# A change to a kernel

A Trainium2 kernel in raw Bass. Each change is traced through the code before it is run; then its result is given, and at the end why.

## The inputs

From the reference program:

~~~python
D_MODEL = 1024
BATCH = 1
SEQ = 128
DEPTH = 2
DEC_BATCH = 1
DEC_SEQ = 256
PAST_LEN = 128
GRID_W = 64
N_Q_HEADS = 8
N_KV_HEADS = 2
GQA_GROUP = N_Q_HEADS // N_KV_HEADS
HEAD_DIM = 64
AXIS_DIM = HEAD_DIM // 2
ATTN_WIDTH = N_Q_HEADS * HEAD_DIM
KV_WIDTH = N_KV_HEADS * HEAD_DIM
ROPE_THETA = 10000.0
Q_BLOCK = 128
HGRN_HEADS = 4
HGRN_K = 128
HGRN_V = 128
HGRN_WIDTH = HGRN_HEADS * HGRN_K
HGRN_CHUNK = 64
N_EXPERTS = 16
N_GROUPS = 4
EXPERTS_PER_GROUP = N_EXPERTS // N_GROUPS
TOP_K = 2
D_FF = 512
EPS = 1e-6
IN_WIDTHS = (ATTN_WIDTH, KV_WIDTH, KV_WIDTH, HGRN_WIDTH, HGRN_WIDTH, HGRN_WIDTH, HGRN_WIDTH, HGRN_WIDTH, D_MODEL, D_MODEL)
IN_COLS = ATTN_WIDTH + 2 * KV_WIDTH + 5 * HGRN_WIDTH + 2 * D_MODEL
kernel_name = 'hybrid_gqa_hgrn2_moe_diffusion_step'
F32 = jnp.float32
_drawn_inputs = setup_inputs
def setup_inputs(seed: int = 0) -> dict:
    key = jax.random.key(seed)
    ks = jax.random.split(key, 32)
    def nrm(k, shape, scale=1.0):
        return jax.random.normal(k, shape, F32) * scale
    return {
        'x_prompt': nrm(ks[0], (BATCH, SEQ, D_MODEL)),
        'x_sample': nrm(ks[1], (DEC_BATCH, DEC_SEQ, D_MODEL)),
        'cache_k': nrm(ks[2], (DEC_BATCH, DEPTH, N_KV_HEADS, PAST_LEN, HEAD_DIM)),
        'cache_v': nrm(ks[3], (DEC_BATCH, DEPTH, N_KV_HEADS, PAST_LEN, HEAD_DIM)),
        'state_fwd': nrm(ks[4], (DEC_BATCH, DEPTH, HGRN_HEADS, HGRN_K, HGRN_V), 0.5),
        'state_bwd': nrm(ks[5], (DEC_BATCH, DEPTH, HGRN_HEADS, HGRN_K, HGRN_V), 0.5),
        'c': nrm(ks[6], (DEC_BATCH, D_MODEL)),
        'c_ctx': nrm(ks[7], (D_MODEL,)),
        'norm1_w': 1.0 + nrm(ks[8], (DEPTH, D_MODEL), 0.02),
        'norm2_w': 1.0 + nrm(ks[9], (DEPTH, D_MODEL), 0.02),
        'w_mod': nrm(ks[10], (DEPTH, D_MODEL, 6 * D_MODEL), 0.5 * D_MODEL ** -0.5),
        'b_mod': nrm(ks[11], (DEPTH, 6 * D_MODEL), 0.02),
        'w_in': nrm(ks[12], (DEPTH, D_MODEL, IN_COLS), D_MODEL ** -0.5),
        'q_norm_w': 1.0 + nrm(ks[13], (DEPTH, HEAD_DIM), 0.02),
        'k_norm_w': 1.0 + nrm(ks[14], (DEPTH, HEAD_DIM), 0.02),
        'hgrn_lb_fwd': 1.0 + nrm(ks[15], (DEPTH, HGRN_WIDTH), 0.1),
        'hgrn_lb_bwd': 1.0 + nrm(ks[16], (DEPTH, HGRN_WIDTH), 0.1),
        'hgrn_norm_w': 1.0 + nrm(ks[17], (DEPTH, HGRN_V), 0.02),
        'w_br_attn': nrm(ks[18], (DEPTH, ATTN_WIDTH, D_MODEL), ATTN_WIDTH ** -0.5),
        'w_br_hgrn': nrm(ks[19], (DEPTH, HGRN_WIDTH, D_MODEL), HGRN_WIDTH ** -0.5),
        'w_out': nrm(ks[20], (DEPTH, D_MODEL, D_MODEL), D_MODEL ** -0.5),
        'w_router': nrm(ks[21], (D_MODEL, N_EXPERTS), D_MODEL ** -0.5),
        'b_router': nrm(ks[22], (N_EXPERTS,), 0.01),
        'w_exp_gate': nrm(ks[23], (DEPTH, N_EXPERTS, D_MODEL, D_FF), D_MODEL ** -0.5),
        'w_exp_up': nrm(ks[24], (DEPTH, N_EXPERTS, D_MODEL, D_FF), D_MODEL ** -0.5),
        'w_exp_down': nrm(ks[25], (DEPTH, N_EXPERTS, D_FF, D_MODEL), D_FF ** -0.5),
    }
def setup_inputs(seed=0):
    import zlib
    import numpy as np
    out = dict(_drawn_inputs(seed))
    spreads = {}
    factors = {'cache_k': 3.142,
     'state_fwd': 8.0,
     'state_bwd': 8.0,
     'norm1_w': 2.798,
     'q_norm_w': 8.0,
     'k_norm_w': 2.86,
     'hgrn_norm_w': 4.239}
    for name, (base, spread) in spreads.items():
        noise = np.random.default_rng([zlib.crc32(name.encode()), seed]).standard_normal(out[name].shape)
        drawn = base * np.exp(spread * noise) if base else spread * noise
        out[name] = __import__('jax').numpy.asarray(drawn.astype(out[name].dtype))
    for name, factor in factors.items():
        out[name] = (out[name] * factor).astype(out[name].dtype)
    return out
~~~

## The kernel

This version passes the check below. Parts that the changes do not touch are left out, as marked.

~~~python
from contextlib import ExitStack
import numpy as np
import concourse.bass as bass
from concourse import mybir
F32 = mybir.dt.float32
I32 = mybir.dt.int32
U8 = mybir.dt.uint8
ALU = mybir.AluOpType
ACT = mybir.ActivationFunctionType
AX = mybir.AxisListType
P = 128
D = 1024
KC = D // P
NT = 3
TOK = NT * P
DEPTH = 2
# ... lines 17 to 19 left out
NE, NG, EPG = 16, 4, 4
FF = 512
BLK = 64
EPS = 1e-6
GRID_W = 64
ROPE_THETA = 10000.0
MAX_EXTRA = 12
# ... lines 27 to 34 stand in the diff
MOD_LEV = 8
COL_MODS = [0, 1, 2, 3, 12, 13, 14, 15]
ROW_MODS = [m for m in range(DEPTH * MODS) if m not in COL_MODS]
# ... lines 38 to 46 left out
MIX_UNITS = [mix_units(L) for L in range(DEPTH)]
# ... lines 48 to 86 left out
UNIT_SLOT = [unit_slots(L)[0] for L in range(DEPTH)]
SLOT_LOADS = [[UNIT_SLOT[L].count(s) for s in range(9)] for L in range(DEPTH)]
EXPERT_LOADS = [6] * 3 + [5] * 6
FIRST_EXPERTS = [[4, 5] + sorted(range(MIX_SLOTS), key=lambda s: unit_slots(L)[1][s]) for L in range(DEPTH)]
# ... lines 91 to 94 left out
                                     + [("i", t) for t in range(NT)] + [("g", 0), ("g", 1)])}
NLEV = 7
LEV_STEPS = NLEV + 1
# ... lines 98 to 104 stand in the diff
C_ID, C_TRI, C_ONE, C_IOTA, C_E64, C_OB, C_BEFORE, C_COS, C_SIN, C_SEL = 0, 128, 256, 384, 448, 464, 480, 496, 624, 752
NCONST = 784
def shape_constants():
    c = np.zeros((P, NCONST), np.float32)
# ... lines 109 to 111 left out
    c[:, C_IOTA:C_IOTA + BLK] = np.arange(BLK)
    c[:, C_E64:C_E64 + NE] = BLK * np.arange(NE)
    c[:, C_OB:C_OB + NE] = (NE - 1) * BLK - BLK * np.arange(NE)
# ... lines 115 to 133 left out
def build(nc, a, o):
# ... lines 135 to 137 left out
    y_scr = nc.dram_tensor("y_scr", [YROWS, D], F32, kind="Internal").ap()
    x_scr = nc.dram_tensor("x_scr", [XROWS, D], F32, kind="Internal").ap()
    with ExitStack() as ctx:
        def sb(name, shape, dt=F32):
            return ctx.enter_context(nc.sbuf_tensor(name, shape, dt))
        def sem(name):
            return ctx.enter_context(nc.semaphore(name))
        ring = sb("ring", [P, 6, 4096])
        xs = sb("xs", [P, NT, D])
        rows_nw = sb("rows_nw", [P, (NT + 1) * D])
        hT_gen = sb("hT_gen", [P, KC * TOK + 9240])
        modb = sb("modb", [P, 3, 2, D])
# ... lines 150 to 152 left out
        gen = hT_gen[:, KC * TOK:KC * TOK + 9240]
# ... lines 154 to 176 left out
        wgt = sb("wgt", [P, 2, NT])
        nov = sb("nov", [1, NE], I32)
# ... lines 179 to 181 left out
        iota = const[:, C_IOTA:C_IOTA + BLK]
        S = ring[:, 4:6, :].rearrange("p a b -> p (a b)")
# ... lines 184 to 194 left out
        MB = modb[:, 0:2].rearrange("p a b c -> p (a b c)")
# ... lines 196 to 200 left out
        qh = gen[:, 0:1536]
        kg = [gen[:, 1536:3072], gen[:, 3072:4608]]
        Cflat = [gen[:, 4608:6156], gen[:, 6156:7704]]
        Cs = [c.rearrange("p (s t) -> p s t", s=SEG) for c in Cflat]
        v_rows = gen[:, 7704:9240].rearrange("p (t c) -> p t c", t=NT)
# ... lines 206 to 210 left out
        mergedS = gen[:, 4608:4608 + KC * TOK].rearrange("p (j t) -> p j t", j=KC)
        gs = gen[:, 2560:3328].rearrange("p (b t) -> p b t", b=2)
        wo_tmp = gen[:, 3328:4352].rearrange("p (b c) -> p b c", b=2)
        weights = [ring[:, s, :] for s in range(6)] + [MB, hT_gen[:, 0:4096], rows_nw[:, :]]
        off = [4096 - KC * TOK]
        def g(n):
            off[0] += n
# ... lines 218 to 223 stand in the diff
        gsil, actb = g(256), g(256)
        aT = g(256).rearrange("p (k s) -> p k s", k=4)
        ysb = [g(512) for _ in range(3)]
# ... lines 227 to 229 left out
        posm = g(NT * NE).rearrange("p (t e) -> p t e", t=NT)
        rlog = y_o[:, 0:TOK]
        sc, sel, rank, top, oh0, oh1, selm, pos, t48, idxa = [g(NT * NE) for _ in range(10)]
# ... lines 233 to 240 stand in the diff
        pX = [ctx.enter_context(nc.psum_tensor(f"pX{i}", [P, 512], F32)) for i in range(4)]
        bank = [pG[0][:, :], pG[1][:, :], pS[:, 0, :], pS[:, 1, :]] + [x[:, :] for x in pX]
        landed = [sem(f"landed{s}") for s in range(9)]
# ... lines 244 to 260 left out
        y_scaled = sem("y_scaled")
        mods_in = sem("mods_in")
        gate_in = sem("gate_in")
# ... lines 264 to 331 left out
        e_gather = sem("e_gather")
        e_xT01 = sem("e_xT01")
        x_zero = sem("x_zero")
        x_put = sem("x_put")
        x_got = [sem(f"x_got{b}") for b in range(3)]
# ... lines 337 to 339 left out
        e_xT = sem("e_xT")
        e_gate = sem("e_gate")
        e_up = sem("e_up")
        e_silu = sem("e_silu")
        e_act = sem("e_act")
        e_aTp = sem("e_aTp")
        e_aT = sem("e_aT")
        e_down = sem("e_down")
        e_y = sem("e_y")
        e_ydma = [sem(f"e_ydma{b}") for b in range(3)]
        v_pe = sem("v_pe")
        v_dve = sem("v_dve")
        v_act = sem("v_act")
        v_gate = sem("v_gate")
# ... lines 354 to 359 stand in the diff
        out_done = sem("out_done")
        block = ctx.enter_context(nc.Block())
        def loads_before(L, s):
# ... lines 363 to 367 left out
        def landed_e(L, s, p):
            return 16 * (loads_before(L, s) + SLOT_LOADS[L][s]) + (p + 1) * 16
# ... lines 370 to 393 left out
        def bc(ap, shape, axis):
            return ap.unsqueeze(axis).broadcast_to(shape)
        @block.sync
        def _(sp):
# ... lines 398 to 406 left out
            def unit(L, name):
# ... lines 408 to 423 left out
                sp.dma_start(dst, src).then_inc(landed[s], 16)
            def expert(L, e, s0, part):
# ... lines 426 to 431 left out
                return sp.dma_start(dst, src).then_inc(landed[s0 + part], 16)
            def count_further(e):
                sp.reg_add(ov, ov, sp.value_load(nov[0:1, bass.ds(e, 1)], min_val=0, max_val=5))
            def further_done(e, gate_and_up=False):
                count_further(e)
                sp.wait_ge(v_pe, sp.snap(ov) * 4 + (V0 - 2 if gate_and_up else V0))
            for L in range(DEPTH):
                for n, name in enumerate(MIX_UNITS[L]):
                    if n >= MIX_SLOTS:
                        sp.wait_ge(group, gno(L, last_group(MIX_UNITS[L][held_before(L, n)])) + 1)
                    elif L > 0:
                        if n == 0:
                            sp.wait_ge(e_down, L * NE - 2)
                            further_done(NE - 3)
                        if n == 1:
                            sp.wait_ge(e_down, L * NE)
                            count_further(NE - 2)
                            further_done(NE - 1)
                            sp.wait_ge(yg_in[NT - 1], 32 * L)
                    unit(L, name)
                    if (L, name) == (0, ("ff", 0)):
                        sp.wait_ge(zeroed, 1)
# ... lines 454 to 459 stand in the diff
                        sp.dma_start(x_scr[XROWS - BLK:XROWS, :].rearrange("p (a c) -> p a c", a=4),
                                     bc(zeros[0:BLK, :], [BLK, 4, 256], 1)).then_inc(x_zero, 16)
                for slot in FIRST_EXPERTS[L]:
# ... lines 463 to 465 left out
                    elif slot == MIX_SLOTS:
                        sp.wait_ge(o_T, NT * (L + 1))
                        if L == 0:
                            for s in (*e_ydma[0:2], v_dma):
                                sp.wait_ge(s, Y0)
                            sp.wait_ge(x_zero, X0)
# ... lines 472 to 477 left out
                sp.wait_ge(e_gather, 2 * (L + 1))
                sp.wait_ge(x_put, 16 * 2 * NT * (L + 1))
                if L > 0:
                    sp.wait_ge(y_all, L)
                    sp.wait_ge(e_xTp, NLOAD * L)
                for row, dst, s in ((NE, xrow_o, xo_first), *((e, xrow[e % 3], x_got[e % 3]) for e in (2, 3, 4))):
                    for hf in range(2):
                        sp.dma_start(dst[BLK * hf:BLK * (hf + 1), :],
                                     x_scr[row * BLK:(row + 1) * BLK, 512 * hf:512 * (hf + 1)]).then_inc(s, 16)
                expert(L, 2, 6, 2)
                def behind(p, c):
                    n, e, s0 = p * 3 + c, p * 3 + (c + 3), 3 * (c % 3)
                    sp.wait_ge(e_gate, p * 3 + (L * NE + c + 1))
                    further_done(n, gate_and_up=True)
                    expert(L, e, s0, 0)
                    sp.wait_ge(e_up, p * 3 + (L * NE + c + 1))
                    expert(L, e, s0, 1)
                    sp.wait_ge(e_down, p * 3 + (L * NE + c + 1))
                    sp.wait_ge(v_pe, sp.snap(ov) * 4 + V0)
# ... lines 497 to 501 left out
            sp.wait_ge(x_done, NT * (DEPTH - 1) + 1)
            sp.dma_start(y_prompt[0], xs[:, 0, :]).then_inc(out_done, 16)
            for t in range(1, NT):
                sp.wait_ge(x_done, NT * (DEPTH - 1) + t + 1)
                sp.dma_start(y_sample[0, (t - 1) * P:t * P, :], xs[:, t, :]).then_inc(out_done, 16)
            sp.wait_ge(out_done, 16 * NT)
            sp.wait_ge(st_stored, 16 * 2 * DEPTH)
            sp.wait_ge(kv_stored, 16 * 2 * DEPTH)
        @block.gpsimd
        def _(pool):
            own = [0]
            def link(ins):
                own[0] += 1
                ins.then_inc(pool_own, 1)
                pool.wait_ge(pool_own, own[0])
            def load_norm(L):
                pool.dma_start(nw[:, :], a["norm2_w"][L:L + 1, :].broadcast_to([P, D])).then_inc(nw_in, 16)
            def load_mod(L, v, dst, s):
                for cnd in range(2):
                    src = bc(mod_scr[L, 2 * v:2 * v + 2, cnd, :], [P, 2, 512], 0)
                    pool.dma_start(modb[:, dst, cnd, :].rearrange("p (a n) -> p a n", a=2), src).then_inc(s, 16)
# ... lines 523 to 527 left out
            for L in range(DEPTH):
                pool.dma_start(brow[0:6 * D // P, L, :], a["b_mod"][L].rearrange("(r c) -> r c", c=P)).then_inc(layer_in, 16)
            for L in range(DEPTH):
                for t in range(NT):
                    mean_root(ms_done, 2 * NT * L + t + 1, t, 1, rstd_done)
                if L == 0:
                    pool.wait_ge(landed[3], 16)
                    for n, (dst, name, w) in enumerate(((qnw, "q_norm_w", HD), (knw, "k_norm_w", HD), (hnw, "hgrn_norm_w", HK))):
                        for l in range(DEPTH):
                            pool.dma_start(dst[:, l, :], a[name][l:l + 1, :].broadcast_to([P, w])).then_inc(small_in, 16)
# ... lines 538 to 604 left out
                for t in range(NT):
                    pool.wait_ge(sg_mul, NT * L + t + 1)
                    s4 = sg[:, t, :].rearrange("p (h v) -> p h v", h=HH)
                    pool.tensor_tensor(s4, s4, bc(hnw[:, L, :], [P, HH, HK], 1), ALU.mult).then_inc(sg_ready, 1)
# ... lines 609 to 612 left out
                load_mod(L, 2, 2, gate_in)
# ... lines 614 to 621 left out
                load_mod(L, 5, 2, gate_in)
                pool.wait_ge(x_zero, X0)
                pool.wait_ge(route_ready, L + 1)
                for t in range(NT):
# ... lines 626 to 633 stand in the diff
                                                bass.IndirectOffsetOnAxis(ap=idx[:, c, t:t + 1], axis=0)
                                                ).then_inc(yg_in[t], 16)
        @block.scalar
        def _(act):
# ... lines 638 to 640 left out
            act.sem_inc(e_silu, 1)
            act.sem_inc(e_y, 1)
# ... lines 643 to 645 left out
            act.activation(prow[0:16, :], prow[0:16, :], ACT.Silu).then_inc(prow_silu, 1)
            act.wait_ge(lb_ready, 1)
            act.activation(lbe[:, 1:3, :], lbe[:, 1:3, :], ACT.Exp).then_inc(lb_ready, 1)
            act.wait_ge(landed[0], 16)
            act.dma_start(xs[:, 0, :], a["x_prompt"][0]).then_inc(x_in, 16)
            act.dma_start(xs[:, 1:3, :], a["x_sample"][0].rearrange("(t p) c -> p t c", p=P)).then_inc(x_in, 16)
# ... lines 652 to 654 left out
            def mod_copy(L, m):
# ... lines 656 to 660 left out
                act.copy(mod_parts(m), ps).then_inc(mod_evac, 1)
            def parts_store(m):
# ... lines 663 to 665 left out
                act.dma_start(part_scr[b].rearrange("q c n -> (q c) n"),
                              modb[0:P:16, 2, 0, 512 * b:512 * (b + 1)]).then_inc(part_out[b], 16)
# ... lines 668 to 698 left out
            def scale_y(L, t):
                act.wait_ge(yg_in[t], 32 * (L + 1))
                y0 = results[:, t, 0, :]
                act.activation(y0, y0, ACT.Identity, scale=wgt[:, 0, t:t + 1]).then_inc(y_scaled, 1)
            def norm1_square(L, t):
                if L == 0:
                    act.wait_ge(x_in, 32)
                else:
                    act.wait_ge(x_done, NT * (L - 1) + t + 1)
# ... lines 708 to 726 left out
            def att(L, k):
# ... lines 728 to 737 left out
                if 1 <= k <= ATT_STEPS:
# ... lines 739 to 742 left out
                    act.copy(PT[:, 1, 0:nk], bank[5][:, 0:nk]).then_inc(at_PTa, 1)
# ... lines 744 to 749 left out
            for L in range(DEPTH):
                if L == 0:
                    for m in range(2):
                        mod_copy(L, m)
                    for t in range(NT):
                        norm1_square(L, t)
                    for m in range(2, MOD_FIRST):
# ... lines 757 to 763 stand in the diff
                for t in range(min(L, 1), NT):
                    norm1_out(L, t)
                for h in range(HH - 1):
# ... lines 767 to 770 left out
                for gk in range(NKV):
                    act.copy(kT[:, gk, :], bank[5 + gk]).then_inc(kT_ready, 1)
# ... lines 773 to 798 left out
                for t in range(NT):
                    ps = sync_group(L, ("i", t))
                    act.copy(v_rows[:, t, :], ps).then_inc(vrow_ready, 1)
# ... lines 802 to 851 left out
                act.activation(sc, bank[3][:, 0:NT * NE], ACT.Sigmoid).then_inc(rt_sc, 1)
                for hf in range(2):
                    act.wait_ge(e_gather, 2 * L + hf + 1)
                    act.copy(xT01[:, :, 4 * hf:4 * hf + 4, :],
                             bank[4 * hf].rearrange("p (k e s) -> p e k s", k=4, e=2)).then_inc(e_xT01, 1)
                act.wait_ge(route_ready, L + 1)
                act.reg_mov(further_l, 0)
                def expert_of(p, c, load=True):
                    n = p * 3 + (L * NE + c)
                    b = c % 3
                    act.wait_ge(e_gate, n + 1)
                    act.wait_ge(e_act, n + 1)
                    act.activation(gsil, bank[2][:, 0:256], ACT.Silu).then_inc(e_silu, 1)
                    act.wait_ge(e_down, n + 1)
                    act.wait_ge(e_ydma[b], p * 32 + ((c // 3 + L * YS[b]) * 32 + YB[b]))
                    act.copy(ysb[b], bank[1]).then_inc(e_y, 1)
                    act.wait_ge(e_y, n + 2)
                    for hf in range(2):
                        act.dma_start(y_scr[bass.ds(p * (3 * BLK) + c * BLK, BLK), 512 * hf:512 * (hf + 1)],
                                      ysb[b][BLK * hf:BLK * (hf + 1), :]).then_inc(e_ydma[b], 16)
                    if load:
                        act.wait_ge(e_xTp, p * 3 + (NLOAD * L + c))
                        for hf in range(2):
# ... lines 875 to 881 stand in the diff
                            act.wait_ge(v_gate, b + 1)
                            act.activation(gsil, bank[6][:, 0:256], ACT.Silu).then_inc(v_act, 1)
                            row = act.snap(further_l, min_val=0, max_val=MAX_EXTRA - 1) * BLK + NE * BLK
                            for hf in range(2):
                                act.dma_start(xrow_o[BLK * hf:BLK * (hf + 1), :],
                                              x_scr[bass.ds(row + BLK, BLK), 512 * hf:512 * (hf + 1)]).then_inc(xo_got, 16)
                            act.wait_ge(v_dve, b * 4 + 5)
                            for hf in range(2):
                                act.dma_start(y_scr[bass.ds(row, BLK), 512 * hf:512 * (hf + 1)],
                                              y_o[BLK * hf:BLK * (hf + 1), :]).then_inc(v_dma, 16)
# ... lines 892 to 909 stand in the diff
            def link(ins):
                own[0] += 1
                ins.then_inc(dve_own, 1)
                dve.wait_ge(dve_own, own[0])
# ... lines 914 to 918 left out
            dve.sem_inc(e_act, 1)
            dve.sem_inc(v_dve, 1)
            dve.memset(half[:, :], -0.5)
            dve.memset(brow[:, :, :], 0.0)
            dve.memset(zeros, 0.0).then_inc(zeroed, 1)
            dve.wait_ge(prow_T, 1)
            for cnd in range(2):
                ins = dve.tensor_copy(cst[:, :, cnd, :], bc(bank[2][:, 8 * cnd:8 * cnd + 8], [P, KC, 16], 2))
# ... lines 927 to 966 left out
            def mod_rows(m):
# ... lines 968 to 972 left out
                dve.tensor_tensor(r, r, mbias[:, l, m % MODS - MOD_FIRST, :],
                                  ALU.add).then_inc(mod_summed, 1)
# ... lines 975 to 978 left out
            def norm1_mean(L, t):
                dve.wait_ge(sq_done, NT * 2 * L + t + 1)
                dve.tensor_scalar(stat[:, t:t + 1], stat[:, t:t + 1], 1.0 / D, EPS, ALU.mult,
                                  ALU.add).then_inc(ms_done, 1)
            def norm1_rows(L, t):
                dve.wait_ge(rstd_done, 2 * NT * L + t + 1)
                dve.tensor_scalar(hrow[:, t, :], xs[:, t, :], stat[:, t:t + 1], None, ALU.mult).then_inc(h_ready, 1)
            def norm1_out(L, t):
                cnd = min(t, 1)
                dve.wait_ge(hT_made, 2 * NT * 2 * L + 2 * t + 1)
                for k in range(4):
                    ins = dve.tensor_scalar(hT[:, k, t * P:(t + 1) * P],
                                            bank[2 + 2 * t][:, P * k:P * (k + 1)],
# ... lines 992 to 1007 stand in the diff
                                  ALU.add).then_inc(ms_done, 1)
                dve.wait_ge(rstd_done, NT * (2 * L + 1) + t + 1)
                h = hrow[:, t, :].rearrange("p (k c) -> p c k", k=KC)
                x, scale, shift = (v.rearrange("p (c k) -> p c k", k=KC)
                                   for v in (xs[:, t, :], modb[:, 1, min(t, 1), :], modb[:, 0, min(t, 1), :]))
                link(dve.scalar_tensor_tensor(h, x, stat[:, t:t + 1], scale, ALU.mult, ALU.mult))
                dve.tensor_tensor(h, h, shift, ALU.add).then_inc(h_ready, 1)
# ... lines 1015 to 1038 left out
            def lev(L, s):
                lev_mask(L, s - 2)
                if s == 0:
                    dve.wait_ge(C_ready, 2 * (L + 1))
                    dve.tensor_tensor(LR[0][0], kg[0], kg[1], ALU.add).then_inc(lv_W, 1)
# ... lines 1044 to 1076 left out
            for L in range(DEPTH):
                if L == 0:
# ... lines 1079 to 1086 left out
                    norm1_out(L, 0)
                    mod_cols(3)
                    for t in range(1, NT):
# ... lines 1090 to 1110 stand in the diff
                    norm1_out(L, 2)
                for d in range(2):
                    dve.memset(Cs[d][:, :, 0:1], 0.0)
                for n in range(2 * NT):
# ... lines 1115 to 1127 left out
                    dve.tensor_scalar(ms, ms, 1.0 / HD, EPS, ALU.mult, ALU.add).then_inc(qk_ms, 1)
# ... lines 1129 to 1142 left out
                for d, kind in enumerate(("ff", "fb")):
                    for h in range(HH):
                        dve.wait_ge(f_sig, 2 * HH * L + HH * d + h + 1)
                        x = kg[d][:, h * TOK:(h + 1) * TOK]
                        dve.tensor_scalar(x, x, omT[:, L, d, h:h + 1], lbT[:, L, d, h:h + 1], ALU.mult,
                                          ALU.add).then_inc(f_done, 1)
# ... lines 1149 to 1156 left out
                    dve.tensor_scalar(kg[d], kg[d], -1.0, 1.0, ALU.mult, ALU.add).then_inc(C_ready, 1)
# ... lines 1158 to 1236 left out
                def xT_view(dst):
                    return dst.rearrange("p (a c) s -> p c a s", a=2)
                def xT_src(b):
                    return bank[b].rearrange("p (c a s) -> p c a s", c=4, a=2)
# ... lines 1241 to 1252 left out
                def t3(x):
                    return x.rearrange("p (t e) -> p t e", t=NT)
                def ranks(out, x, n):
# ... lines 1256 to 1260 left out
                    before = const[:, C_BEFORE:C_BEFORE + 16]
# ... lines 1262 to 1279 left out
                dve.tensor_tensor(selm, oh0, oh1, ALU.add).then_inc(rt_sel, 1)
# ... lines 1281 to 1293 left out
                link(dve.tensor_tensor(Pm[:, :, :, :], iota.unsqueeze(1).unsqueeze(1).broadcast_to([P, NT, 2, BLK]),
                                       posm[:, :, 0:2].unsqueeze(3).broadcast_to([P, NT, 2, BLK]),
                                       ALU.is_equal))
                dve.sem_inc(e_P, 1)
                link(dve.tensor_scalar(novf, cnt, float(BLK), None, ALU.is_gt))
                for b in range(2, TOK // BLK):
                    link(dve.scalar_tensor_tensor(novf, cnt, float(BLK * b), novf, ALU.is_gt, ALU.add))
                dve.tensor_copy(nov[:, :], novf[0:1, :])
                link(dve.tensor_tensor_scan(ovs, ones[:, 0:NE], novf, 0.0, ALU.mult, ALU.add))
                link(dve.tensor_tensor(ovs, ovs, novf, ALU.subtract))
                link(dve.scalar_tensor_tensor(ob, ovs, float(BLK), const[:, C_OB:C_OB + NE], ALU.mult, ALU.add))
                link(dve.scalar_tensor_tensor(t3(idxa), t3(pos), float(BLK), bc(ob, [P, NT, NE], 1),
                                              ALU.is_ge, ALU.mult))
                link(dve.tensor_tensor(idxa, idxa, pos, ALU.add))
                link(dve.tensor_tensor(t3(idxa), t3(idxa), bc(const[:, C_E64:C_E64 + NE], [P, NT, NE], 1), ALU.add))
                for c, oh in enumerate((oh0, oh1)):
                    link(dve.tensor_tensor(t48, idxa, oh, ALU.mult))
# ... lines 1311 to 1333 stand in the diff
                                              ALU.mult).then_inc(v_dve, 1)
                            dve.wait_ge(v_pe, b * 4 + 6)
                            dve.tensor_copy(aT_dst(aT_o), aT_src(6)).then_inc(v_dve, 1)
                            dve.wait_ge(v_pe, b * 4 + 7)
# ... lines 1338 to 1351 stand in the diff
                return pe.transpose(out, in_, ident[0:n, 0:n])
            def unit_in(L, name):
                s, n = landed_n(L, name)
                pe.wait_ge(landed[s], n)
# ... lines 1356 to 1369 left out
            def mod(L, m):
                w = unit_in(L, ("mod", m))
                ps = start_group(L, ("mod", m))
                if m == 0:
                    pe.wait_ge(layer_in, 16 * DEPTH)
# ... lines 1375 to 1415 left out
            def idle_products(n, b):
                for _ in range(n):
                    pe.matmul(bank[b], ident, const[:, 0:512], start=True, stop=True)
# ... lines 1419 to 1479 left out
            def block64(dst_gate, dst_up, x, wg, wu):
                last = []
                for dst, w in ((dst_gate, wg), (dst_up, wu)):
                    if w is None:
                        continue
                    for k in range(KC):
                        for hf in range(2):
                            ins = pe.matmul(dst[64 * hf:64 * hf + 64, 0:256], x[:, k, :], w[:, k, 256 * hf:256 * (hf + 1)],
                                            start=(k == 0), stop=(k == KC - 1))
                    last.append(ins)
                return last[-1]
# ... lines 1491 to 1496 left out
            def down64(dst, x, w):
                for k in range(4):
                    for hf in range(2):
                        ins = pe.matmul(dst[64 * hf:64 * hf + 64, :], x[:, k, :], w[:, k, 512 * hf:512 * (hf + 1)],
                                        start=(k == 0), stop=(k == 3))
                return ins
            def turn(dst, src, n, c0=0):
                for c in range(c0, n):
                    ins = transpose(dst[:, P * c:P * (c + 1)], src[:, P * c:P * (c + 1)])
                return ins
            further = pe.alloc_register("pe_further")
            pe.reg_mov(further, 0)
            pe.sem_inc(v_pe, V0)
            pe.wait_ge(setup_in, 16 * 6)
            pe.wait_ge(prow_silu, 1)
            transpose(bank[2][:, 0:48], prow[:, :], 48).then_inc(prow_T, 1)
# ... lines 1513 to 1520 stand in the diff
                            idle_products(3 if m == 0 else 2, 7)
                        else:
# ... lines 1523 to 1542 left out
                for t in range(NT):
                    pe.wait_ge(qk_ready, 2 * NT * L + t + 1)
                    turn(bank[2 + t], Q[:, t, :], 4).then_inc(qk_T, 1)
# ... lines 1546 to 1612 left out
                for t in range(NT):
                    pe.wait_ge(o_ready, NT * L + t + 1)
                    turn(bank[3 + t], orow[:, t, :], 4).then_inc(o_T, 1)
# ... lines 1616 to 1649 left out
                for t in range(NT + 1):
                    before = list(range(min(t, NT)))
# ... lines 1652 to 1662 left out
                for hf in range(2):
                    gather01(bank[4 * hf], hf).then_inc(e_gather, 1)
                pe.wait_ge(e_xT01, 2 * (L + 1))
                def expert_of(p, c, turned=True):
                    n = p * 3 + (L * NE + c)
                    b = c % 3
                    s0, nth = 3 * b, p + c // 3
                    wg, wu = (weights[s0 + i].rearrange("p (k n) -> p k n", k=KC) for i in range(2))
                    wd = weights[s0 + 2].rearrange("p (k n) -> p k n", k=4)
                    pe.wait_ge(landed[s0], landed_e(L, s0, nth))
                    pe.wait_ge(e_silu, n + 1)
                    block64(bank[2], None, xT[b], wg, None).then_inc(e_gate, 1)
                    pe.wait_ge(landed[s0 + 1], landed_e(L, s0 + 1, nth))
# ... lines 1676 to 1682 stand in the diff
                    if turned:
                        turn(bank[4], xrow[(b + 1) % 3], 4, 2).then_inc(e_xTp, 1)
                    pe.wait_ge(e_aT, n + 1)
                    pe.wait_ge(landed[s0 + 2], landed_e(L, s0 + 2, nth))
# ... lines 1687 to 1694 stand in the diff
                            pe.wait_ge(xo_got, done * 32 + 1)
# ... lines 1696 to 1714 stand in the diff
_OUTS = [(1, P, D), (1, 2 * P, D), (1, DEPTH, NKV, P, HD), (1, DEPTH, NKV, P, HD),
         (1, DEPTH, HH, HK, HK), (1, DEPTH, HH, HK, HK)]
def kernel(**inputs):
# ... lines 1718 to 1735 left out
~~~

## The check

Each version is built for the chip and then run in the instruction-level simulator with its race detector on. The run must end, and the outputs must be finite and agree with the reference within bounds. A version can fail by a data race, a semaphore race, a deadlock, NaN or inf, wrong values, a read of memory that it has not written, or a refusal by the build. The simulator fills memory that was never written with NaN and refuses most reads of bytes that still belong to an earlier tile.

## Change 1, to the kernel above

~~~diff
--- before.py
+++ after.py
@@ -27,8 +27,10 @@
 YROWS = (NE + MAX_EXTRA) * BLK
 XROWS = YROWS + BLK
 FAR = 10000.0
-NLOAD = NE - 1
-YS = [(NE + 2 - b) // 3 for b in range(3)]
+NLOAD = NE - 2
+XS = [len(range(s, NE, 3)) for s in (3, 4, 2)]
+IDLE_TURN = 7
+YS = [(NE + 1 - b) // 3 for b in range(3)]
 MODS = 12
 MOD_FIRST = 4
 MOD_BEHIND = {"hq": 4, "fb": 6}
@@ -98,7 +100,7 @@
 LEV_TILES = LEV_STEPS * NT
 O_BANK = (6, 7, 2)
 SMALL_LOADS = 16 * 13
-X0 = 16 * (XROWS // P + 1)
+X0 = 16 * (XROWS // P + 2)
 Y0 = 16 * (MAX_EXTRA * BLK // P) // 3
 V0 = 3
 YB = [Y0, Y0, 1]
@@ -218,6 +220,7 @@
             assert off[0] <= 9240
             return gen[:, off[0] - n:off[0]]
         Pm = g(NT * 2 * BLK).rearrange("p (t e s) -> p t e s", t=NT, e=2)
+        lastP = g(NT * P).rearrange("p (t n) -> p t n", t=NT)
         xrow = [g(512) for _ in range(3)]
         xT01 = g(2 * KC * BLK).rearrange("p (e k s) -> p e k s", e=2, k=KC)
         xT = [xT01[:, 0], xT01[:, 1], g(KC * BLK).rearrange("p (k s) -> p k s", k=KC)]
@@ -233,8 +236,8 @@
         cmp1, cmp2 = gsil[:, 0:192], actb[:, 0:192]
         gsum, grank, gb = g(12), g(12), g(12)
         cnt, novf, ovs, ob = g(16), g(16), g(16), g(16)
-        idxf, wsum, wrec = g(6), g(NT), g(NT)
-        results = gen[:, 0:2 * NT * D].rearrange("p (t c d) -> p t c d", t=NT, c=2)
+        idxf, wsum, wrec, wlast = g(6), g(NT), g(NT), g(NT)
+        results = S[:, 0:2 * NT * D].rearrange("p (t c d) -> p t c d", t=NT, c=2)
         zeros = S[:, 7936:8192]
         pG = [ctx.enter_context(nc.psum_tensor(f"pG{i}", [P, 512], F32)) for i in range(2)]
         pS = ctx.enter_context(nc.psum_tensor("pS", [P, 2, 512], F32))
@@ -354,6 +357,10 @@
         v_dma = sem("v_dma")
         y_all = sem("y_all")
         yg_in = [sem(f"yg_in{t}") for t in range(NT)]
+        last_onehot = sem("last_onehot")
+        last_turned = sem("last_turned")
+        last_weights = sem("last_weights")
+        last_out = sem("last_out")
         x_done = sem("x_done")
         dve_own = sem("dve_own")
         pool_own = sem("pool_own")
@@ -454,6 +461,8 @@
                         for i, r in enumerate(range(NE * BLK, YROWS, P)):
                             sp.dma_start(y_scr[r:r + P, :].rearrange("p (a c) -> p a c", a=4),
                                          bc(zeros, [P, 4, 256], 1)).then_inc((*e_ydma[0:2], v_dma)[i % 3], 16)
+                        sp.dma_start(y_scr[(NE - 1) * BLK:NE * BLK, :].rearrange("p (a c) -> p a c", a=4),
+                                     bc(zeros[0:BLK, :], [BLK, 4, 256], 1)).then_inc(x_zero, 16)
                         for r in range(0, XROWS - BLK, P):
                             sp.dma_start(x_scr[r:r + P, :].rearrange("p (a c) -> p a c", a=4),
                                          bc(zeros, [P, 4, 256], 1)).then_inc(x_zero, 16)
@@ -626,8 +635,8 @@
                     for c in range(2):
                         pool.indirect_dma_start(x_scr[:, :], bass.IndirectOffsetOnAxis(ap=idx[:, c, t:t + 1], axis=0),
                                                 hrow[:, t, :], None).then_inc(x_put, 16)
-                pool.wait_ge(e_xT, NLOAD * (L + 1))
                 pool.wait_ge(y_all, L + 1)
+                pool.wait_ge(landed[1], landed_e(L, 1, NE // 3))
                 for t in range(NT):
                     for c in range(2):
                         pool.indirect_dma_start(results[:, t, c, :], None, y_scr[:, :],
@@ -757,7 +766,6 @@
                         mod_copy(L, m)
                 else:
                     norm1_square(L, 0)
-                    scale_y(L - 1, 2)
                     norm1_out(L, 0)
                     norm1_square(L, 1)
                     norm1_square(L, 2)
@@ -875,7 +883,9 @@
                             act.dma_start(xrow[(b + 1) % 3][BLK * hf:BLK * (hf + 1), :],
                                           x_scr[bass.ds(p * (3 * BLK) + (c + 4) * BLK, BLK),
                                                 512 * hf:512 * (hf + 1)]).then_inc(x_got[(b + 1) % 3], 16)
-                    more = act.value_load(nov[0:1, bass.ds(p * 3 + c, 1)], min_val=0, max_val=5)
+                    further_blocks(p * 3 + c)
+                def further_blocks(e):
+                    more = act.value_load(nov[0:1, bass.ds(e, 1)], min_val=0, max_val=5)
                     with act.If(more > 0):
                         with act.Fori(0, more):
                             b = act.snap(further)
@@ -892,18 +902,28 @@
                             act.reg_add(further, further, 1)
                             act.reg_add(further_l, further_l, 1)
                 expert_of(0, 0, False)
-                with act.Fori(0, 4) as p:
+                with act.Fori(0, 3) as p:
                     for c in range(1, 4):
                         expert_of(p, c)
                 for c in range(1, 4):
+                    expert_of(3, c, c < 3)
+                for c in range(1, 3):
                     expert_of(4, c, False)
+                further_blocks(NE - 1)
                 for j in range(3):
                     act.wait_ge(e_ydma[j], 32 * YS[j] * (L + 1) + YB[j])
                 act.wait_ge(v_dma, act.snap(further) * 32 + Y0)
                 act.wait_ge(xo_got, act.snap(further) * 32 + 1)
                 act.sem_inc(y_all, 1)
-                for t in range(2 if L + 1 < DEPTH else NT):
-                    scale_y(L, t)
+                n = L * NE + NE - 1
+                act.wait_ge(e_gate, n + 1)
+                act.wait_ge(e_act, n + 1)
+                act.activation(gsil, bank[2][:, 0:256], ACT.Silu).then_inc(e_silu, 1)
+                scale_y(L, 0)
+                scale_y(L, 1)
+                act.wait_ge(e_down, n + 1)
+                act.copy(ysb[0], bank[1]).then_inc(e_y, 1)
+                scale_y(L, 2)
         @block.vector
         def _(dve):
             own = [0]
@@ -992,16 +1012,38 @@
                                             modT[:, L, 1, k, cnd:cnd + 1], modT[:, L, 0, k, cnd:cnd + 1],
                                             ALU.mult, ALU.add)
                 ins.then_inc(hT_v, 1)
-            def combine(L, t, part):
+            def pair(L, t):
                 y0, y1 = results[:, t, 0, :], results[:, t, 1, :]
-                if part == 0:
-                    dve.wait_ge(yg_in[t], 32 * (L + 1))
-                    dve.wait_ge(y_scaled, NT * L + t + 1)
-                    link(dve.scalar_tensor_tensor(y0, y1, wgt[:, 1, t:t + 1], y0, ALU.mult, ALU.add))
-                elif part == 1:
-                    link(dve.tensor_tensor(y0, y0, modb[:, 2, min(t, 1), :], ALU.mult))
-                else:
-                    dve.tensor_tensor(xs[:, t, :], xs[:, t, :], y0, ALU.add).then_inc(x_done, 1)
+                dve.wait_ge(yg_in[t], 32 * (L + 1))
+                dve.wait_ge(y_scaled, NT * L + t + 1)
+                link(dve.scalar_tensor_tensor(y0, y1, wgt[:, 1, t:t + 1], y0, ALU.mult, ALU.add))
+            def gated(t):
+                y0 = results[:, t, 0, :]
+                link(dve.tensor_tensor(y0, y0, modb[:, 2, min(t, 1), :], ALU.mult))
+            def into_x(t, y):
+                return dve.tensor_tensor(xs[:, t, :], xs[:, t, :], y, ALU.add)
+            def last_gated(L, t):
+                y1 = results[:, t, 1, :]
+                dve.wait_ge(last_out, NT * L + t + 1)
+                for hf in range(2):
+                    ins = dve.tensor_tensor(y1[:, 512 * hf:512 * (hf + 1)], bank[2 + 2 * t + hf],
+                                            modb[:, 2, min(t, 1), 512 * hf:512 * (hf + 1)], ALU.mult)
+                link(ins)
+            def last_added(L, t):
+                y0 = results[:, t, 0, :]
+                dve.wait_ge(last_out, NT * L + t + 1)
+                for hf in range(2):
+                    ins = dve.tensor_tensor(y0[:, 512 * hf:512 * (hf + 1)], bank[2 + 2 * t + hf],
+                                            y0[:, 512 * hf:512 * (hf + 1)], ALU.add)
+                link(ins)
+            def combine_first(L):
+                dve.wait_ge(gate_in, 16 * 4 * (L + 1))
+                pair(L, 0)
+                gated(0)
+                link(into_x(0, results[:, 0, 0, :]))
+                pair(L, 1)
+                last_gated(L, 0)
+                into_x(0, results[:, 0, 1, :]).then_inc(x_done, 1)
             def norm2(L, t):
                 dve.wait_ge(sq_done, NT * (2 * L + 1) + t + 1)
                 dve.tensor_scalar(stat[:, t:t + 1], stat[:, t:t + 1], 1.0 / D, EPS, ALU.mult,
@@ -1090,21 +1132,20 @@
                         norm1_out(L, t)
                     dve.wait_ge(small_in, SMALL_LOADS)
                 else:
-                    dve.wait_ge(gate_in, 16 * 4 * L)
-                    for part in range(3):
-                        combine(L - 1, 0, part)
-                    combine(L - 1, 1, 0)
+                    combine_first(L - 1)
+                    last_added(L - 1, 1)
                     norm1_mean(L, 0)
-                    combine(L - 1, 1, 1)
+                    gated(1)
                     norm1_rows(L, 0)
-                    combine(L - 1, 1, 2)
+                    into_x(1, results[:, 1, 0, :]).then_inc(x_done, 1)
                     dve.wait_ge(mc_evac, MOD_FIRST * (L + 1))
                     norm1_out(L, 0)
-                    combine(L - 1, 2, 0)
-                    combine(L - 1, 2, 1)
+                    pair(L - 1, 2)
+                    last_added(L - 1, 2)
                     norm1_mean(L, 1)
-                    combine(L - 1, 2, 2)
+                    gated(2)
                     norm1_rows(L, 1)
+                    into_x(2, results[:, 2, 0, :]).then_inc(x_done, 1)
                     norm1_mean(L, 2)
                     norm1_out(L, 1)
                     norm1_rows(L, 2)
@@ -1311,23 +1352,26 @@
                     link(dve.tensor_reduce(idxf[:, NT * c:NT * (c + 1)], t3(t48), AX.X, ALU.add))
                 dve.tensor_copy(idx[:, :, :].rearrange("p c t -> p (c t)"), idxf).then_inc(route_ready, 1)
                 dve.wait_ge(route_ready, L + 1)
-                def expert_of(p, c, turned=True):
-                    n = p * 3 + (L * NE + c)
+                def activated(n):
                     dve.wait_ge(e_up, n + 1)
                     dve.wait_ge(e_silu, n + 2)
                     dve.tensor_tensor(by_pairs(actb), pairs(bank[3][:, 0:256]), pairs(gsil),
                                       ALU.mult).then_inc(e_act, 1)
                     dve.wait_ge(e_aTp, n + 1)
                     dve.tensor_copy(aT_dst(aT), aT_src(5)).then_inc(e_aT, 1)
+                def expert_of(p, c, turned=True):
+                    activated(p * 3 + (L * NE + c))
                     if turned:
                         dve.wait_ge(e_xTp, p * 3 + (NLOAD * L + c))
                         dve.tensor_copy(xT_view(xT[(c + 1) % 3]), xT_src(4)).then_inc(e_xT, 1)
-                    more = dve.value_load(nov[0:1, bass.ds(p * 3 + c, 1)], min_val=0, max_val=5)
+                    further_blocks(p * 3 + c, xT[c % 3])
+                def further_blocks(e, x):
+                    more = dve.value_load(nov[0:1, bass.ds(e, 1)], min_val=0, max_val=5)
                     with dve.If(more > 0):
                         with dve.Fori(0, more):
                             b = dve.snap(further)
                             dve.wait_ge(v_pe, b * 4 + 4)
-                            dve.tensor_copy(xT_view(xT[c % 3]), xT_src(7)).then_inc(v_dve, 1)
+                            dve.tensor_copy(xT_view(x), xT_src(7)).then_inc(v_dve, 1)
                             dve.wait_ge(v_pe, b * 4 + 5)
                             dve.wait_ge(v_act, b + 1)
                             dve.tensor_tensor(by_pairs(actb), pairs(bank[7][:, 0:256]), pairs(gsil),
@@ -1338,14 +1382,31 @@
                             dve.wait_ge(v_dma, b * 32 + Y0)
                             dve.tensor_copy(y_o, bank[7]).then_inc(v_dve, 1)
                             dve.reg_add(further, further, 1)
+                e = NE - 1
+                link(dve.tensor_tensor(wlast.unsqueeze(2), t3(sc)[:, :, e:e + 1], t3(selm)[:, :, e:e + 1], ALU.mult))
+                link(dve.tensor_tensor(wlast, wlast, wrec, ALU.mult))
+                dve.wait_ge(e_gather, 2 * (L + 1))
+                link(dve.tensor_tensor(Pm[:, :, :, :], iota.unsqueeze(1).unsqueeze(1).broadcast_to([P, NT, 2, BLK]),
+                                       posm[:, :, e:e + 1].unsqueeze(3).broadcast_to([P, NT, 2, BLK]), ALU.is_equal))
+                P3 = Pm.rearrange("p t e s -> p t (e s)")
+                dve.tensor_tensor(P3, P3, bc(wlast, [P, NT, 2 * BLK], 2), ALU.mult).then_inc(last_onehot, 1)
                 expert_of(0, 0, False)
-                with dve.Fori(0, 5) as p:
+                dve.wait_ge(last_turned, L + 1)
+                dve.tensor_copy(lastP, bank[0][:, 0:NT * P].rearrange("p (t n) -> p t n", t=NT)).then_inc(last_weights, 1)
+                with dve.Fori(0, 4) as p:
                     for c in range(1, 4):
                         expert_of(p, c)
-            dve.wait_ge(gate_in, 16 * 4 * DEPTH)
-            for t in range(NT):
-                for part in range(3):
-                    combine(DEPTH - 1, t, part)
+                for c in range(1, 3):
+                    expert_of(4, c)
+                further_blocks(NE - 1, xT[1])
+                activated(L * NE + NE - 1)
+            combine_first(DEPTH - 1)
+            for t in range(1, NT):
+                if t > 1:
+                    pair(DEPTH - 1, t)
+                last_added(DEPTH - 1, t)
+                gated(t)
+                into_x(t, results[:, t, 0, :]).then_inc(x_done, 1)
         @block.tensor
         def _(pe):
             def transpose(out, in_, n=P):
@@ -1513,8 +1574,7 @@
             pe.wait_ge(cst_ready, 1)
             for L in range(DEPTH):
                 if L > 0:
-                    pe.wait_ge(e_y, NE * L + 1)
-                    idle_products(21, 2)
+                    idle_products(IDLE_TURN, 0)
                 else:
                     for m in range(MOD_FIRST):
                         if m < MOD_FIRST - 1:
@@ -1676,7 +1736,7 @@
                     pe.wait_ge(e_act, n + 1)
                     block64(None, bank[3], xT[b], None, wu).then_inc(e_up, 1)
                     if turned:
-                        pe.wait_ge(x_got[(b + 1) % 3], p * 32 + 32 * (NLOAD // 3 * L + 1))
+                        pe.wait_ge(x_got[(b + 1) % 3], p * 32 + 32 * (XS[(b + 1) % 3] * L + 1))
                         turn(bank[4], xrow[(b + 1) % 3], 2)
                     pe.wait_ge(e_act, n + 2)
                     turn(bank[5], actb, 2).then_inc(e_aTp, 1)
@@ -1687,8 +1747,17 @@
                     pe.wait_ge(e_y, n + 1)
                     down64(bank[1], aT, wd).then_inc(e_down, 1)
                     pe.wait_ge(route_ready, L + 1)
-                    more = pe.value_load(nov[0:1, bass.ds(p * 3 + c, 1)], min_val=0, max_val=5)
+                    further_blocks(p * 3 + c, c, xT[b])
+                    if turned:
+                        pe.wait_ge(e_xT, p * 3 + (NLOAD * L + c))
+                def further_blocks(e, c, x, before=()):
+                    s0 = 3 * (c % 3)
+                    wg, wu = (weights[s0 + i].rearrange("p (k n) -> p k n", k=KC) for i in range(2))
+                    wd = weights[s0 + 2].rearrange("p (k n) -> p k n", k=4)
+                    more = pe.value_load(nov[0:1, bass.ds(e, 1)], min_val=0, max_val=5)
                     with pe.If(more > 0):
+                        for i in before:
+                                pe.wait_ge(landed[i], landed_e(L, i, NE // 3))
                         with pe.Fori(0, more):
                             done = pe.snap(further)
                             pe.wait_ge(xo_first, 32 * (L + 1))
@@ -1696,19 +1765,48 @@
                             pe.wait_ge(v_dve, done * 4 + 1)
                             turn(bank[7], xrow_o, 4).then_inc(v_pe, 1)
                             pe.wait_ge(v_dve, done * 4 + 2)
-                            block64(bank[6], None, xT[b], wg, None).then_inc(v_gate, 1)
-                            block64(None, bank[7], xT[b], None, wu).then_inc(v_pe, 1)
+                            block64(bank[6], None, x, wg, None).then_inc(v_gate, 1)
+                            block64(None, bank[7], x, None, wu).then_inc(v_pe, 1)
                             pe.wait_ge(v_dve, done * 4 + 3)
                             turn(bank[6], actb, 2).then_inc(v_pe, 1)
                             pe.wait_ge(v_dve, done * 4 + 4)
                             down64(bank[7], aT_o, wd).then_inc(v_pe, 1)
                             pe.reg_add(further, further, 1)
-                    if turned:
-                        pe.wait_ge(e_xT, p * 3 + (NLOAD * L + c))
+                def last_expert():
+                    n = L * NE + NE - 1
+                    wg, wu = (weights[i].rearrange("p (k n) -> p k n", k=KC) for i in range(2))
+                    wd = weights[2].rearrange("p (k n) -> p k n", k=4)
+                    further_blocks(NE - 1, 0, xT[1], range(3))
+                    pe.wait_ge(landed[0], landed_e(L, 0, NE // 3))
+                    pe.wait_ge(e_silu, n + 1)
+                    block64(bank[2], None, xT[0], wg, None).then_inc(e_gate, 1)
+                    pe.wait_ge(landed[1], landed_e(L, 1, NE // 3))
+                    pe.wait_ge(e_act, n + 1)
+                    block64(None, bank[3], xT[0], None, wu).then_inc(e_up, 1)
+                    pe.wait_ge(e_act, n + 2)
+                    turn(bank[5], actb, 2).then_inc(e_aTp, 1)
+                    pe.wait_ge(e_aT, n + 1)
+                    pe.wait_ge(landed[2], landed_e(L, 2, NE // 3))
+                    pe.wait_ge(e_y, n + 1)
+                    down64(bank[1], aT, wd).then_inc(e_down, 1)
+                    pe.wait_ge(last_weights, L + 1)
+                    pe.wait_ge(e_y, n + 2)
+                    for t in range(NT):
+                        for u in range(2):
+                            ins = pe.matmul(bank[2 + 2 * t + u], lastP[64 * u:64 * u + 64, t, :],
+                                            ysb[0][64 * u:64 * u + 64, :], start=True, stop=True)
+                        ins.then_inc(last_out, 1)
                 expert_of(0, 0, False)
-                with pe.Fori(0, 5) as p:
+                pe.wait_ge(last_onehot, L + 1)
+                for t in range(NT):
+                    ins = transpose(bank[0][:, P * t:P * (t + 1)], Pm[:, t, :, :].rearrange("p e s -> p (e s)"))
+                ins.then_inc(last_turned, 1)
+                with pe.Fori(0, 4) as p:
                     for c in range(1, 4):
                         expert_of(p, c)
+                for c in range(1, 3):
+                    expert_of(4, c)
+                last_expert()
 _INS = ["x_prompt", "x_sample", "cache_k", "cache_v", "state_fwd", "state_bwd", "c", "c_ctx", "norm1_w", "norm2_w",
         "w_mod", "b_mod", "w_in", "q_norm_w", "k_norm_w", "hgrn_lb_fwd", "hgrn_lb_bwd", "hgrn_norm_w", "w_br_attn",
         "w_br_hgrn", "w_out", "w_router", "b_router", "w_exp_gate", "w_exp_up", "w_exp_down"]
~~~

### Trace

1. Hunks in order.
 - Constants: `NLOAD` 15→14; new `XS`, `IDLE_TURN`; `YS` and `X0` altered.
 - `lastP` (384 columns) and `wlast` (3) join `gen`; `results` moves from `gen` to `S` (ring slots 4, 5).
 - Four semaphores `last_*`.
 - SP zeroes y_scr rows 960..1023.
 - Pool's gather waits on `landed[1]` instead of `e_xT`.
 - ACT: `scale_y(L-1, 2)` moved; `further_blocks` split out; expert 15 stays on chip.
 - DVE: `combine` becomes `pair`, `gated`, `last_gated`, `last_added`, `into_x`; a weighted one-hot is built in `Pm`.
 - PE: idle products go to bank 0 and the `e_y` wait is gone; `last_expert` writes banks 2 to 7.

2. Zero DMAs. XROWS = 28*64+64 = 1856. `range(0, 1792, 128)` gives 14, plus the tail and the new one: 16 DMAs, 256. `X0 = 16*(14+2)` = 256. Pool waits `x_zero` for X0 before its scatters and so before the gather, hence expert 15's first-block rows read as zeros. No later writer touches them: ACT stores only experts 0..14 and rows from 1024 on.

3. Turn counts. PE turns in experts 1..12 (`Fori(0, 4)`), 13 and 14: 14 = `NLOAD`. Expert 1 waits `e_xT` 14L+1, expert 14 waits 14L+14. DVE has the same calls. They match.

4. xrow loads. SP loads rows 2, 3, 4. ACT loads row e+4 in experts 1..9 and in `expert_of(3, c, c < 3)` for 10 and 11, so rows 5..15. Per buffer: xrow[0] gets 3,6,9,12,15 (5); xrow[1] gets 4,7,10,13 (4); xrow[2] gets 2,5,8,11,14 (5). `XS` = [5,4,5]. Expert 14 (p=4, c=2) waits x_got[0] at 128+32 = 160, the fifth load. Expert 12 (p=3, c=3) waits x_got[1] at 96+32 = 128, the fourth. In layer 1 expert 12 waits 96+32*5 = 256 = 8 loads. Right.

5. y stores. Experts 0..14 give five stores per buffer; YS = (17-b)//3 = 5,5,5. The final `act.copy(ysb[0], bank[1])` overwrites expert 12's source, but ACT has waited `32*YS[0]*(L+1)+YB[0]`. Closed.

6. Does the gather into S hit live weights? `results` covers S columns 0..6143, slots 4 and 5. Expert 13 is the last to use slots 3..5, expert 14 uses 6..8 and 15 uses 0..2. Pool waits `y_all`, which follows expert 14's store, so PE's `e_down` for 14, which lies behind expert 13 and its further blocks on PE. `EXPERT_LOADS` gives slots 4 and 5 five loads, all used. SP's next load of slot 4 waits `o_T`. In layer 1 ACT passes `norm1_out` for all t before its projection copies; tile 2 is normalised after `into_x(2, ...)`. The output location of `norm1_square` is left out.

7. `landed_e(L, 1, NE // 3)` is p=5, the sixth load, equal to expert 15's nth 4+3//3 = 5. SP issues it from `e_up` of expert 12, independent of Pool, so no cycle arises.

8. Order for expert 15. ACT: expert 14, `further_blocks(15)`, `y_all`, silu, scale 0 and 1, copy, scale 2. PE: expert 14, `further_blocks(15)`, gate, up, turn, down, final products. DVE: expert 14, `further_blocks(NE - 1, xT[1])`, `activated(15)`. The three agree. The further blocks now precede the main block while xT[0] holds expert 15's rows; they use xT[1], last read by expert 13. Their weights are guarded by `for i in before`. At n=15 the PE waits are e_silu 16 (1+15), e_act 16 then 17, e_y 16 then 17; each has its increment. In layer 1, n=16 waits e_y 17, satisfied.

9. One-hot. `Pm` is overwritten after `e_gather` 2(L+1), so `gather01` has finished with it. The equality result is linked before the in-place multiply. Both copies of 64 slots form 128 columns; transposed, lastP holds slot u*64+s by token. PE writes bank 0 after `e_xT01` 2(L+1), so ACT's read of it is over. DVE copies it after `last_turned`, and PE waits `last_weights`. The operands `wrec`, `sc` and all 16 columns of `posm` rest on left-out lines; `posm` has NT*NE columns and `selm` is printed as `oh0 + oh1`.

10. Final products: K = 64, rows 64u..64u+63 in both operands, M = 128, N = 512, one bank each. The row tiles u=0 and u=1 go to different banks, so they do not access the same PSUM bank at the same time, which the Trainium skill's PSUM page rules out.

11. Are banks 2 to 7 free? Bank 2: read by the silu, whose result DVE used before e_act 17. Bank 3: e_act 17. Bank 4: `e_xT` waited in expert 14. Bank 5: `e_aT` 16. Bank 7: the last `tensor_copy(y_o, bank[7])` precedes `activated(15)` on DVE, whose queue the skill's PSUM page calls strict FIFO, so e_aT covers it. Bank 6: its ACT read precedes `v_act`, its DVE read `v_dve`. All closed.

12. Next layer. Idle products write bank 0, already drained through `last_weights`; bank 1 is covered by e_y 17. Tile 0's transpose into banks 2, 3 needs `norm1_rows(L, 0)`, behind `last_gated` and `last_added(1)`. Tile 1's, into 4, 5, follows as well; tile 2's, into 6, 7, follows `last_added(2)`. Hidden early groups cannot be judged.

13. DVE combination. Tile 0: x += gate*pair, linked; then y1 = gate*PSUM, linked, after `pair` used y1; then x += y1 with `x_done`. Tiles 1, 2: y0 += PSUM, gated, added, each linked. One PSUM input each. `x_done` counts 1,2,3 in order. y_scaled 3 comes from ACT's last `scale_y(L, 2)`, after e_down 16, which does not need DVE's combination. `gate_in` 64(L+1) equals four DMAs a layer. Tokens past slot 63 match no iota and take their row from y_scr with `wgt`; others get zero there plus `wlast`. No double count.

14. Space in `gen`. Printed allocations from 1024: Pm 384, lastP 384, xrow 1536, xT 1536, gsil/actb 512, aT 256, ysb 1536, posm 48, ten times 48, small 36+64+15, total 7811 with `idxf`'s group. Left-out buffers remain (xrow_o, aT_o, y_o, seemingly 1280), about 9091 of 9240. The exact total cannot be formed, but it appears to fit.

15. Weighing: every printed count agrees and no order is missing. The riskiest new access is the final products' overwrite of banks 2 to 7, closed by e_act, e_xT and e_aT; next is the gather into slots 4 and 5, closed by `y_all`. The residue is in left-out lines: `posm`, the `gen` total and norm scratch. The forecast is a pass.

Verdict before the run: it passes the check (chance of passing: 80 in 100).

### Result

The version passed the check. It also gave the right result on a Trainium2 chip.

## Why change 1 passed

A near version failed with a data race:

~~~text
RaceCondition: Single-core race (core 0)
READ(hT_gen) without proper synchronization with prior op WRITE(hT_gen) that updates x_got2 to 176, but this READ only waited on x_got2 >= 160. The prior op is SDMA packets on HWDGE queue of SP (qSPDynamicHW) engines 0,1,2,3,4,5,6,7,8,9,10,11,12,13,14,15 (#148 on engine 0).
Prior Instruction I-447 :  SP DMACopy out=[dt.float32@hT_gen_set+5888:[[12312, 64], [1, 512]]] in=[dt.float32@x_scr_set+131072:[[1024, 64], [1, 512]]] queue=qSPDynamicHW mode=Copy oob_is_err=True cce_op=AluOpType.bypass single_packet=False ant_dge_precooked=False  update:S[x_got2]+=16
[cut]
~~~

From that version to this one:

~~~diff
--- before.py
+++ after.py
@@ -29,5 +29,5 @@
 FAR = 10000.0
 NLOAD = NE - 2
-XS = [(NE - b) // 3 for b in (1, 3, 2)]
+XS = [len(range(s, NE, 3)) for s in (3, 4, 2)]
 IDLE_TURN = 7
 YS = [(NE + 1 - b) // 3 for b in range(3)]
~~~

The change makes the `xrow` loads uneven. `with act.Fori(0, 3) as p` plus `expert_of(3, c, c < 3)` load rows 5 to 15, and SP loads 2, 3 and 4. `xrow[0]` gets rows 3, 6, 9, 12, 15; `xrow[1]` gets 4, 7, 10, 13; `xrow[2]` gets 2, 5, 8, 11, 14: five, four and five loads a layer, 32 increments each. The old `NLOAD // 3 * L` held because all three then got five. Now PE waits on `XS[(b + 1) % 3] * L + 1`, and `len(range(s, NE, 3)) for s in (3, 4, 2)` gives [5, 4, 5].

The near version's `(NE - b) // 3 for b in (1, 3, 2)` gives [5, 4, 4]. In layer 1, expert 1 then waits for 32*(4+1) = 160, which layer 0's five loads already meet. The message names an SP load from element 131072 = 2*64*1024 of `x_scr`, row block 2, raising `x_got2` to 176. That is the first half of layer 1's first load, which needs 192. The reader is cut off; it is likely PE's `turn(bank[4], xrow[(b + 1) % 3], 2)`.

The rule, from the message and the DMA page, is that a read ordered by its load's own semaphore must wait for the full completion count of that load.

The trace in hindsight. Step 4 decided it: it listed the rows per buffer and reached [5, 4, 5], the very table the near version had wrong. Its layer 1 sum was done only for `xrow[1]`; for `xrow[2]` it is 32*6 = 192.

Step 13 is false in "gated, added, each linked": for tiles 1 and 2 the add is `into_x(...).then_inc(x_done, 1)`, with no `link`.

Step 6's "SP's next load of slot 4 waits `o_T`" rests on left-out branches; the printed wait stands under `slot == MIX_SLOTS`. Step 9's `posm` and `wrec`, and step 14's remaining 1280 columns, also rested on left-out lines. The pass settles the `gen` space, and for the run's inputs the values and orders in doubt.

To carry over. When a change drops a load from a rotation over several buffers, list the loads of each buffer and compute each per-layer wait for layer 1, since a base that is one load short is already met by the previous layer.
